# A change to a kernel

A Trainium2 kernel in Tile. Each change is traced through the code before it is run; then its result is given, and at the end why.

## The reference

~~~python
import jax, jax.numpy as jnp
from jax import lax
import numpy as np
D_MODEL = 1024
BATCH = 1
SEQ = 1024
DEPTH = 1
N_SB_HEADS = 8
SB_HEAD_DIM = 64
SB_WIDTH = N_SB_HEADS * SB_HEAD_DIM
POOL_WINDOWS = (2, 4, 8, 16)
N_POOL_GROUPS = len(POOL_WINDOWS)
POOL_GROUP_DIM = 128
POOL_WIDTH = N_POOL_GROUPS * POOL_GROUP_DIM
MIX_WIDTH = SB_WIDTH + POOL_WIDTH
IN_PROJ_WIDTH = 3 * SB_WIDTH + POOL_WIDTH
Q_BLOCK = 128
N_EXPERT_GROUPS = 4
EXPERTS_PER_GROUP = 4
N_EXPERTS = N_EXPERT_GROUPS * EXPERTS_PER_GROUP
TOP_K_IN_GROUP = 2
EXPERT_HIDDEN = 512
DEEPNORM_ALPHA = (2.0 * DEPTH) ** 0.25
DEEPNORM_BETA = (8.0 * DEPTH) ** -0.25
LN_EPS = 1e-5
N_MOD = 6
kernel_name = "hybrid_stickbreak_pool_hmoe_deepnorm_adaln"
def layer_norm(x, gain=None, bias=None):
    xf = x.astype(jnp.float32)
    mu = jnp.mean(xf, axis=-1, keepdims=True)
    var = jnp.mean(jnp.square(xf - mu), axis=-1, keepdims=True)
    y = (xf - mu) * lax.rsqrt(var + LN_EPS)
    if gain is not None:
        y = y * gain.astype(jnp.float32) + bias.astype(jnp.float32)
    return y.astype(x.dtype)
def stick_breaking_attention(q, k, v):
    seq = q.shape[2]
    scale = SB_HEAD_DIM ** -0.5
    outs = []
    for blk in range(seq // Q_BLOCK):
        start = blk * Q_BLOCK
        end = start + Q_BLOCK
        qb = q[:, :, start:end]
        kb = k[:, :, :end]
        vb = v[:, :, :end]
        z = jnp.einsum('bhqd,bhkd->bhqk', qb, kb).astype(jnp.float32) * scale
        q_pos = start + jnp.arange(Q_BLOCK)[:, None]
        k_pos = jnp.arange(end)[None, :]
        causal = k_pos < q_pos
        log_beta = jnp.where(causal, jax.nn.log_sigmoid(z), -jnp.inf)
        log_not_beta = jnp.where(causal, jax.nn.log_sigmoid(-z), 0.0)
        after = lax.cumsum(log_not_beta, axis=3, reverse=True) - log_not_beta
        att = jnp.exp(log_beta + after)
        outs.append(jnp.einsum('bhqk,bhkd->bhqd', att.astype(vb.dtype), vb))
    return jnp.concatenate(outs, axis=2)
def causal_pool_minus_self(xg, window):
    seq = xg.shape[1]
    xf = xg.astype(jnp.float32)
    cs = jnp.cumsum(xf, axis=1)
    lag = jnp.pad(cs, ((0, 0), (window, 0), (0, 0)))[:, :seq]
    count = jnp.minimum(jnp.arange(seq) + 1, window).astype(jnp.float32)
    mean = (cs - lag) / count[None, :, None]
    return (mean - xf).astype(xg.dtype)
def multiscale_pool(p, w_pool, pool_scale):
    b, s, _ = p.shape
    groups = [causal_pool_minus_self(p[..., g * POOL_GROUP_DIM:(g + 1) * POOL_GROUP_DIM], w)
              for g, w in enumerate(POOL_WINDOWS)]
    pooled = jnp.stack(groups, axis=2)
    mixed = jnp.einsum('bsgc,gce->bsge', pooled, w_pool).reshape(b, s, POOL_WIDTH)
    return mixed * pool_scale
def hierarchical_moe(u, w_rg, b_rg, w_re, b_re, w_gate, w_up, w_down):
    t, d = u.shape
    g_logits = (u @ w_rg).astype(jnp.float32) + b_rg.astype(jnp.float32)
    g_prob = jax.nn.softmax(g_logits, axis=-1)
    g_p, g_idx = lax.top_k(g_prob, 1)
    e_logits = ((u @ w_re).astype(jnp.float32) + b_re.astype(jnp.float32)).reshape(
        t, N_EXPERT_GROUPS, EXPERTS_PER_GROUP)
    e_sel = jnp.take_along_axis(e_logits, g_idx[:, :, None], axis=1)[:, 0]
    e_top, e_idx = lax.top_k(e_sel, TOP_K_IN_GROUP)
    e_w = jax.nn.softmax(e_top, axis=-1) * g_p
    expert_id = g_idx * EXPERTS_PER_GROUP + e_idx
    combine = jnp.sum(jax.nn.one_hot(expert_id, N_EXPERTS, dtype=jnp.float32) * e_w[..., None],
                      axis=1)
    y = jnp.zeros((t, d), jnp.float32)
    for e in range(N_EXPERTS):
        h = jax.nn.silu(u @ w_gate[e]) * (u @ w_up[e])
        y = y + combine[:, e:e + 1] * (h @ w_down[e]).astype(jnp.float32)
    return y.astype(u.dtype)
def setup_inputs(seed: int = 0) -> dict:
    key = jax.random.key(seed)
    ks = jax.random.split(key, 20)
    f32 = jnp.float32
    n = lambda k, shape, s: jax.random.normal(k, shape, f32) * s
    d = D_MODEL
    w_in = n(ks[4], (DEPTH, d, IN_PROJ_WIDTH), d ** -0.5)
    v_cols = jnp.zeros((IN_PROJ_WIDTH,), f32).at[2 * SB_WIDTH:3 * SB_WIDTH].set(1.0)
    w_in = w_in * (1.0 + (DEEPNORM_BETA - 1.0) * v_cols)
    return {
        "x": n(ks[0], (BATCH, SEQ, d), 1.0),
        "c": n(ks[1], (BATCH, d), 1.0),
        "w_ada": n(ks[2], (DEPTH, d, N_MOD * d), 0.1 * d ** -0.5),
        "b_ada": n(ks[3], (DEPTH, N_MOD * d), 0.01),
        "w_in": w_in,
        "w_pool": n(ks[5], (DEPTH, N_POOL_GROUPS, POOL_GROUP_DIM, POOL_GROUP_DIM), POOL_GROUP_DIM ** -0.5),
        "pool_scale": 1.0 + n(ks[6], (DEPTH, POOL_WIDTH), 0.05),
        "w_out": n(ks[7], (DEPTH, MIX_WIDTH, d), DEEPNORM_BETA * MIX_WIDTH ** -0.5),
        "ln1_g": 1.0 + n(ks[8], (DEPTH, d), 0.02),
        "ln1_b": n(ks[9], (DEPTH, d), 0.02),
        "w_router_group": n(ks[10], (DEPTH, d, N_EXPERT_GROUPS), d ** -0.5),
        "b_router_group": n(ks[11], (DEPTH, N_EXPERT_GROUPS), 0.01),
        "w_router_expert": n(ks[12], (DEPTH, d, N_EXPERTS), d ** -0.5),
        "b_router_expert": n(ks[13], (DEPTH, N_EXPERTS), 0.01),
        "w_gate": n(ks[14], (DEPTH, N_EXPERTS, d, EXPERT_HIDDEN), d ** -0.5),
        "w_up": n(ks[15], (DEPTH, N_EXPERTS, d, EXPERT_HIDDEN), DEEPNORM_BETA * d ** -0.5),
        "w_down": n(ks[16], (DEPTH, N_EXPERTS, EXPERT_HIDDEN, d), DEEPNORM_BETA * EXPERT_HIDDEN ** -0.5),
        "ln2_g": 1.0 + n(ks[17], (DEPTH, d), 0.02),
        "ln2_b": n(ks[18], (DEPTH, d), 0.02),
    }
def reference(x, c, w_ada, b_ada, w_in, w_pool, pool_scale, w_out, ln1_g, ln1_b,
              w_router_group, b_router_group, w_router_expert, b_router_expert,
              w_gate, w_up, w_down, ln2_g, ln2_b):
    b, s, d = x.shape
    heads = lambda t: t.reshape(b, s, N_SB_HEADS, SB_HEAD_DIM).transpose(0, 2, 1, 3)
    for layer in range(DEPTH):
        mod = jax.nn.silu(c) @ w_ada[layer] + b_ada[layer]
        shift1, scale1, gate1, shift2, scale2, gate2 = [m[:, None, :] for m in jnp.split(mod, N_MOD, axis=-1)]
        u = layer_norm(x) * (1.0 + scale1) + shift1
        proj = u @ w_in[layer]
        q, k, v, p = jnp.split(proj, [SB_WIDTH, 2 * SB_WIDTH, 3 * SB_WIDTH], axis=-1)
        o_sb = stick_breaking_attention(heads(q), heads(k), heads(v))
        o_sb = o_sb.transpose(0, 2, 1, 3).reshape(b, s, SB_WIDTH)
        o_pool = multiscale_pool(p, w_pool[layer], pool_scale[layer])
        mixed = jnp.concatenate([o_sb, o_pool], axis=-1) @ w_out[layer]
        x = layer_norm(DEEPNORM_ALPHA * x + (1.0 + gate1) * mixed, ln1_g[layer], ln1_b[layer])
        u = layer_norm(x) * (1.0 + scale2) + shift2
        y = hierarchical_moe(u.reshape(b * s, d), w_router_group[layer], b_router_group[layer],
                             w_router_expert[layer], b_router_expert[layer],
                             w_gate[layer], w_up[layer], w_down[layer]).reshape(b, s, d)
        x = layer_norm(DEEPNORM_ALPHA * x + (1.0 + gate2) * y, ln2_g[layer], ln2_b[layer])
    return x
_drawn_inputs = setup_inputs
def setup_inputs(seed=0):
    import zlib
    import numpy as np
    out = dict(_drawn_inputs(seed))
    spreads = {}
    factors = {'b_ada': 6.167,
     'pool_scale': 3.402,
     'ln1_g': 24.574,
     'ln1_b': 23.372,
     'b_router_group': 200.0,
     'b_router_expert': 200.0,
     'ln2_g': 23.757,
     'ln2_b': 23.998,
     'w_router_expert': 19.226,
     'w_router_group': 6.523,
     'w_gate': 5.814,
     'w_up': 5.431,
     'w_down': 5.434}
    for name, (base, spread) in spreads.items():
        noise = np.random.default_rng([zlib.crc32(name.encode()), seed]).standard_normal(out[name].shape)
        drawn = base * np.exp(spread * noise) if base else spread * noise
        out[name] = __import__('jax').numpy.asarray(drawn.astype(out[name].dtype))
    for name, factor in factors.items():
        out[name] = (out[name] * factor).astype(out[name].dtype)
    return out
~~~

## The kernel

This version passes the check below. Parts that the changes do not touch are left out, as marked.

~~~python
from contextlib import ExitStack
import numpy as np
import concourse.bass as bass
import concourse.tile as tile
from concourse import mybir
from concourse._compat import with_exitstack
F32 = mybir.dt.float32
F32R = mybir.dt.float32r
BF16 = mybir.dt.bfloat16
I32 = mybir.dt.int32
AF = mybir.ActivationFunctionType
OP = mybir.AluOpType
PSUM = bass.MemoryType.PSUM
DRAM = bass.MemoryType.DRAM
P = 128
S = 1024
D = 1024
NT = S // P
KC = D // P
HD = 64
HB = 64
PICK = (mybir.EngineType.Pool, lambda nc: nc.gpsimd)
HALF = (slice(0, HD), slice(HD, P))
TG = 2
NPAIR = 4
# ... lines 26 to 34 left out
L2 = 1
L4 = 2
NB = 2
PY = 1
PT = 0.0
NFILL = 47
NSB = NFILL - 2
# ... lines 42 to 47 left out
PRE = 0
# ... lines 49 to 55 left out
LS = 800
BS1 = 14
BR1 = 2
BS2 = 16
BR2 = 2
BATCH = ((1, 0), (3, 2), (5, 4), (6, 6), (7, 7))
ADA = (0, 2, 4, 6, 8, 11, 14, 17, 20)
# ... lines 63 to 74 stand in the diff
FL = 2
UP = tuple(range(8))
DN = tuple(range(7, -1, -1))
ORDERS = (UP, UP, DN, DN)
WINDOWS = (2, 4, 8, 16)
def row_bcast(ap, n, off=0):
    return bass.AP(tensor=ap.tensor, offset=ap.offset + off, ap=[[0, P], [1, n]])
@with_exitstack
def hybrid_layer(ctx: ExitStack, tc: tile.TileContext, x, c, w_ada, b_ada, w_qk, w_v, w_p, w_pool,
                 pool_scale, w_out, ln1_g, ln1_b, w_r, b_r, w_moe, ln2_g, ln2_b, eye, out):
    nc = tc.nc
    consts = ctx.enter_context(tc.tile_pool(name="consts", bufs=1))
    dram = ctx.enter_context(tc.tile_pool(name="dram", bufs=1, space=DRAM))
    pss = ExitStack()
    ps = pss.enter_context(tc.tile_pool(name="ps", bufs=2, space=PSUM))
    ybuf = dram.tile([S, D], F32, name="ybuf")
    u2d = dram.tile([S, D], F32, name="u2d")
# ... lines 92 to 96 left out
    ident = consts.tile([P, P], F32, name="ident")
    nc.sync.dma_start(ident, eye)
    tri = consts.tile([P, P], BF16, name="tri")
    nc.vector.tensor_scalar(tri, diff, 0.0, None, op0=OP.is_gt)
    mlim = consts.tile([P, P], F32, name="mlim")
    nc.vector.tensor_scalar(mlim, tri, -0.5, 3.0e38, op0=OP.add, op1=OP.mult)
    zcol = consts.tile([P, 1], F32, name="zcol")
    nc.gpsimd.memset(zcol, 0.0)
# ... lines 105 to 117 left out
    def after(a, b, c=mybir.DependencyClass.NoSync):
        tc.add_manual_dep(b.ins, a.ins.name, mybir.DependencyInfo(c, mybir.DependencyReason.DATA), reason="order")
    def layer_norm_stats(src, st):
# ... lines 121 to 126 left out
        nc.vector.tensor_scalar(rs, mv[:, 1:2], EPS, None, op0=OP.add)
        nc.gpsimd.tensor_tensor(rs, rs, nhalf, op=OP.pow)
        return mv[:, 0:1], rs
    low, attn, ph = ExitStack(), ExitStack(), ExitStack()
    hold = ctx.enter_context(tc.tile_pool(name="hold", bufs=1))
    arena = hold.tile([P, 4, D], F32, name="arena")
    mixT = hold.tile([P, KC, S], F32, name="mixT")
    if True:
        up = ph.enter_context(tc.tile_pool(name="up", side="right", bufs=1))
        uh = up.tile([P, KC, S], F32R, name="uh")
        ul = up.tile([P, KC, S], F32R, name="ul")
        wi = ph.enter_context(tc.tile_pool(name="wi", side="right", bufs=2))
        sgl = [None]
        def load_w(src, raw=None, m="av"):
            raw_first = raw is not None
            if raw is None:
# ... lines 143 to 145 left out
            if m[0] == "a":
                ih = nc.scalar.activation(h, raw, AF.Copy)
                if raw_first and SGA:
                    after(sgl[0], ih)
            elif m[0] == "v":
                nc.vector.tensor_copy(h, raw)
            else:
                nc.gpsimd.tensor_copy(h, raw)
            l = wi.tile([P, KC, P], F32R, name="wl")
            (nc.vector if m[1] == "v" else nc.gpsimd).tensor_sub(l, raw, h)
# ... lines 156 to 167 stand in the diff
            Q[cpair] = qk.tile([P, S], F32, name="q")
# ... lines 169 to 176 stand in the diff
                                           accum_out=mod[:, d:d + 1])
        with ExitStack() as p1:
            wvp = p1.enter_context(tc.tile_pool(name="wvp", side="right", bufs=1))
            wvl = wvp.tile([P, KC, 512], F32R, name="wvl")
            wvh = wvp.tile([P, KC, 512], F32R, name="wvh")
            def v_mm(pv, i, k):
                ts = slice(i * P, (i + 1) * P)
                nc.tensor.matmul(pv, uh[:, k, ts], wvh[:, k], start=k == 0, stop=False)
                nc.tensor.matmul(pv, uh[:, k, ts], wvl[:, k], start=False, stop=False)
                nc.tensor.matmul(pv, ul[:, k, ts], wvh[:, k], start=False, stop=k == KC - 1)
            def half_mm(k, n, zqk, pv):
                cs = slice(n * 512, (n + 1) * 512)
# ... lines 189 to 194 left out
            def modulate(k, n):
                cs = slice(n * 512, (n + 1) * 512)
                s1, h1 = mod[:, 8 + k:9 + k], mod[:, k:k + 1]
                nc.scalar.activation(uh[:, k, cs], xT[:, k, cs], AF.Identity, bias=h1, scale=s1)
                nc.vector.tensor_scalar(xT[:, k, cs], xT[:, k, cs], s1, h1, op0=OP.mult, op1=OP.add)
                (nc.vector if (k, n) in ULV else nc.gpsimd).tensor_sub(ul[:, k, cs], xT[:, k, cs], uh[:, k, cs])
            def accumulators():
                zqk, zv = ps.tile([P, 1024], F32, name="zz"), ps.tile([P, 1024], F32, name="zz")
                return zqk, [ps.tile([P, 512], F32, name="mm") for _ in range(2)] + [zv[:, :512], zv[:, 512:]]
            xT = mixT
            with ExitStack() as p0:
                adap = p0.enter_context(tc.tile_pool(name="adap", bufs=AB))
                st = p0.enter_context(tc.tile_pool(name="st", bufs=3))
# ... lines 208 to 210 left out
                nc.scalar.activation(sc, cc, AF.Sigmoid)
                nc.vector.tensor_mul(sc, sc, cc)
                cb = adap.tile([P, KC, P], F32, name="wada")
                nc.vector.tensor_copy(cb, sc[:, :, None].to_broadcast([P, KC, P]))
                pz = ps.tile([P, 1024], F32, name="zz")
                for k in range(KC):
                    nc.tensor.matmul(pz[:, k * P:(k + 1) * P], cb[:, k], ident, start=True, stop=True)
                if SGD:
                    nc.vector.tensor_copy(sg, pz)
                else:
                    sgl[0] = nc.scalar.activation(sg, pz, AF.Copy)
                def x_tile(i):
                    xt = arena[:, i] if i < 4 else adap.tile([P, D], F32, name="wada")
                    nc.sync.dma_start(xt, x[i * P:(i + 1) * P])
                    mean, rs = layer_norm_stats(xt, st)
                    nb = st.tile([P, 1], F32, name="nb")
                    if XN[i] != "a":
                        nc.vector.tensor_scalar(nb, mean, -1.0, None, op0=OP.mult)
                        eng = nc.gpsimd if XN[i] == "p" else nc.vector
                        eng.tensor_scalar(xt, xt, nb, rs, op0=OP.add, op1=OP.mult)
                    else:
                        nc.vector.tensor_scalar(nb, mean, rs, -1.0, op0=OP.mult, op1=OP.mult)
                        nc.scalar.activation(xt, xt, AF.Identity, bias=nb, scale=rs)
                    for g in range(2):
                        pt = ps.tile([P, 4, P], F32, name="tr")
                        for j in range(4):
                            nc.tensor.transpose(pt[:, j], xt[:, (4 * g + j) * P:(4 * g + j + 1) * P], ident)
                        dst = xT[:, 4 * g:4 * g + 4, i * P:(i + 1) * P]
                        if (i, g) in XD:
                            nc.vector.tensor_copy(dst, pt)
                        else:
                            ev = nc.scalar.activation(dst, pt, AF.Copy)
# ... lines 243 to 255 left out
                for k in range(KC):
# ... lines 257 to 260 left out
                    ada(8 + k, arena[:, k % 4] if k >= 4 else adap.tile([P, D], F32, name="wada"))
                    ada(k, adap.tile([P, D], F32, name="wada"))
# ... lines 263 to 267 left out
                    nc.scalar.activation(wvh[:, k], wvr, AF.Copy)
                    nc.gpsimd.tensor_sub(wvl[:, k], wvr, wvh[:, k])
                    nc.vector.tensor_scalar(mod[:, 8 + k:9 + k], mod[:, 8 + k:9 + k], 1.0, None, op0=OP.add)
# ... lines 271 to 274 left out
            V = ctx.enter_context(tc.tile_pool(name="vp", bufs=1)).tile([P, NPAIR, NT, P], F32, name="V")
            qk0 = low.enter_context(tc.tile_pool(name="qk0", bufs=1))
            qe, ke = new_q(0), new_k(0)
            def evacuate(n, zqk, pv):
                cs = slice(n * 512, (n + 1) * 512)
                qe(zqk[:, :512], cs)
                ke(zqk[:, 512:], cs)
                for i in range(4):
                    nc.scalar.activation(V[:, :, 4 * n + i], pv[i].rearrange("p (c t) -> p c t", c=NPAIR), AF.Copy)
# ... lines 284 to 286 left out
            zqk, pv = accumulators()
            for k in range(KC):
                modulate(k, 1)
                half_mm(k, 1, zqk, pv)
                for d in range(16 + ADA[k], 16 + ADA[k + 1]):
                    ada(d, arena[:, d % 4])
            evacuate(1, zqk, pv)
# ... lines 294 to 384 stand in the diff
            pT = pp.tile([P, S], F32, name="pT")
            wpl = pp.tile([P, P], F32, name="wpl")
            nc.sync.dma_start(wpl, w_pool[:, g])
            yield from proj_steps(wf, lambda p, cs: nc.scalar.activation(pT[:, cs], p, AF.Copy))
            side.append(pool_tail(g, pT, wpl))
        def pool_tail(g, pT, wpl):
            w = WINDOWS[g]
            cur, step = pT, 1
            sa = mixT[:, 4 + g]
            nc.gpsimd.tensor_copy(sa[:, S - 1:], pT[:, S - 1:])
            while step < w:
                n2 = S - step
                for a in range(0, n2, 344):
                    b = min(a + 344, n2)
                    nc.gpsimd.tensor_add(sa[:, a:b], cur[:, a:b], cur[:, a + step:b + step])
                cur = sa
                step *= 2
                yield
            for a in range(0, S, 512):
                cs = slice(a, a + 512)
                b = min(a + 512, S - w)
                nc.gpsimd.tensor_scalar(sa[:, a:b], sa[:, a:b], 1.0 / w, None, op0=OP.mult)
                if b < a + 512:
                    nc.gpsimd.tensor_mul(sa[:, b:S], sa[:, b:S], rcnt[:, 16 - w:])
# ... lines 409 to 411 left out
            for n in range(2):
                cs = slice(n * 512, (n + 1) * 512)
                pm = ps.tile([P, 512], F32, name="mm")
                nc.tensor.matmul(pm, wpl, sa[:, cs], start=True, stop=True)
                nc.scalar.activation(mixT[:, 4 + g, cs], pm, AF.Copy, scale=pscale[:, g:g + 1])
        side = []
        def proj_steps(wf, evac):
            h, l = wf
            for n in range(2):
                cs = slice(n * 512, (n + 1) * 512)
                po = ps.tile([P, 512], F32, name="mm")
# ... lines 423 to 429 left out
        def fillers():
            seq = FILL
            wn = w_first
            for n, f in enumerate(seq):
                wf = wn
                if n + 1 < len(seq):
                    wn = load_f(seq[n + 1])
                if isinstance(f, int):
                    yield from pool_group(f, wf)
# ... lines 439 to 480 stand in the diff
            nc.vector.tensor_scalar(mod[:, a:a + 8], mod[:, a:a + 8], 1.0, None, op0=OP.add)
        nc.vector.tensor_scalar(mod[:, 40:48], mod[:, 40:48], 1.0, None, op0=OP.add)
        pt = ps.tile([P, 512], F32, name="tr")
        nc.tensor.transpose(pt[:32, :P], mod[:, 16:48], ident)
        rowsb = consts.tile([P, P], F32, name="rowsb")
        nc.scalar.activation(rowsb[:32], pt[:32, :P], AF.Copy)
        nc.sync.dma_start(modrow[:], rowsb[:32])
        pps.close()
        ph.close()
    vrow = [V[:, r].rearrange("p n t -> p (n t)") for r in range(NPAIR)]
# ... lines 491 to 493 left out
    p3 = p3s.enter_context(tc.tile_pool(name="p3", side="right", bufs=1))
    wos = ExitStack()
    wo = wos.enter_context(tc.tile_pool(name="wo", side="right", bufs=1))
# ... lines 497 to 500 left out
    def load_wout(ks):
        for k in ks:
            wt = (vrow[0], vrow[1], sg)[k % 3]
            nc.sync.dma_start(wt, w_out[:, k])
            nc.scalar.activation(woh[:, k], wt, AF.Copy)
            (nc.gpsimd if k in WOP else nc.vector).tensor_sub(wol[:, k], wt, woh[:, k])
    load_wout(range(WO[0]))
# ... lines 508 to 530 left out
    L = rt.tile([P, NT, 20], F32, name="L")
# ... lines 532 to 534 left out
    for p, r in enumerate(TURNS):
# ... lines 536 to 540 left out
    for r in range(2):
        nc.gpsimd.iota(tok_i[:, r:r + 1], pattern=[[0, 1]], base=ORDERS[3][NT - 1 - r] * P - NOTOK, channel_multiplier=1)
    nc.vector.tensor_copy(tok, tok_i)
    pay = rt.tile([P, NT, 2, 2], F32, name="pay")
    for n, i in enumerate(ORDERS[3]):
        nc.gpsimd.iota(pay.bitcast(I32)[:, n, :, 0], pattern=[[0, 2]], base=i * P, channel_multiplier=1)
    slot = rt.tile([P, NT, 2], I32, name="slot")
    mcum = rt.tile([P, NT + 1, 16], BF16, name="mcum")
    nc.vector.memset(mcum[:, 0], 0.0)
    rank_of, cntf = L[0:1, 3, :ND], L[0:1, 4, :NE]
    perm, cntp = (L.bitcast(I32)[0:1, r, :ND] for r in (5, 6))
    nc.vector.memset(T, 0.0)
    nc.vector.memset(Ti[:, :, 0], NOTOK)
# ... lines 554 to 561 stand in the diff
        nc.vector.tensor_scalar(var, var, scale, EPS, op0=OP.mult, op1=OP.add)
        nc.gpsimd.tensor_tensor(var, var, nhalf, op=OP.pow)
    def square_sum(xt, nm):
        sq = p3.tile([P, 1], F32, name="sq", bufs=2)
        junk = p3.tile([P, D], BF16, name="junk")
        nc.scalar.activation(junk, xt, AF.Square, bias=nm, accum_out=sq)
        inv_std(sq, 1.0 / D)
        return sq
    def bn_sum(xt):
        bn = p3.tile([P, 2, 6], F32, name="bn")
        for h in range(2):
            nc.vector.bn_stats(bn[:, h], xt[:, h * 512:(h + 1) * 512])
        mv = p3.tile([P, 2], F32, name="mv", bufs=2)
        nc.vector.bn_aggr(mv, bn.rearrange("p a b -> p (a b)"))
        nc.vector.tensor_scalar(mv[:, 0:1], mv[:, 0:1], -1.0, None, op0=OP.mult)
        inv_std(mv[:, 1:2], 1.0)
        return mv[:, 0:1], mv[:, 1:2]
    def affine(xt, nm, rs, g, b, cut, order=lambda *a: None):
        v, p = slice(0, cut), slice(cut, D)
        order("d", nc.vector.scalar_tensor_tensor(xt[:, v], xt[:, v], nm, g[:, v], op0=OP.add, op1=OP.mult))
        nc.vector.scalar_tensor_tensor(xt[:, v], xt[:, v], rs, b[:, v], op0=OP.mult, op1=OP.add)
        order("p", nc.gpsimd.tensor_scalar(xt[:, p], xt[:, p], nm, rs, op0=OP.add, op1=OP.mult))
        nc.gpsimd.tensor_mul(xt[:, p], xt[:, p], g[:, p])
        nc.gpsimd.tensor_add(xt[:, p], xt[:, p], b[:, p])
    def wout_pre(n):
        ts = slice(order[n] * P, (order[n] + 1) * P)
        nc.sync.dma_start(XR[n % 3], x[ts])
        for ks in (slice(0, 3), slice(4, 8)):
            split_mix(n, ks)
    def split_mix(n, ks):
        ts = slice(order[n] * P, (order[n] + 1) * P)
        mh = MH[n % 2]
        nc.scalar.activation(mh[:, ks], mixT[:, ks, ts], AF.Copy)
        nc.vector.tensor_sub(ML[n % 2][:, ks], mixT[:, ks, ts], mh[:, ks])
    def wout_mm(n):
        ts = slice(order[n] * P, (order[n] + 1) * P)
        mh, ml, xt = MH[n % 2], ML[n % 2], XR[n % 3]
        split_mix(n, slice(3, 4))
        if n + 1 < NT:
# ... lines 601 to 604 left out
        hs = p3.tile([P, 2], F32, name="hs", bufs=2)
        ks = (0, 1, 2, 4, 5, 6, 7, 3)
        for h in range(2):
            cs = slice(h * 512, (h + 1) * 512)
            pm = ps.tile([P, 512], F32, name="mm")
            for k in ks:
                nc.tensor.matmul(pm, mh[:, k], woh[:, k, cs], start=k == ks[0], stop=False)
                nc.tensor.matmul(pm, mh[:, k], wol[:, k, cs], start=False, stop=False)
                nc.tensor.matmul(pm, ml[:, k], woh[:, k, cs], start=False, stop=k == ks[-1])
# ... lines 614 to 616 left out
            nc.vector.scalar_tensor_tensor(xt[:, cs], xt[:, cs], ALPHA, pm, op0=OP.mult, op1=OP.add,
                                           accum_out=hs[:, h:h + 1])
            yield
        last = n == NT - 1
        if last:
            nm, rs = bn_sum(xt)
        else:
            nm = p3.tile([P, 1], F32, name="nm", bufs=2)
            nc.vector.tensor_scalar(nm, hs[:, 0:1], hs[:, 1:2], -1.0 / D, op0=OP.add, op1=OP.mult)
            rs = square_sum(xt, nm)
        affine(xt, nm, rs, g1, b1, SPLIT)
        sx = p3.tile([P, 1], F32, name="sx", bufs=2)
        nc.scalar.activation(AX, xt, AF.Copy, scale=ALPHA, accum_out=sx)
        nc.sync.dma_start(ybuf[ts], AX)
        if last:
            nm, rs = bn_sum(xt)
        else:
            nm = p3.tile([P, 1], F32, name="nm", bufs=2)
            nc.vector.tensor_scalar(nm, sx, -1.0 / (D * ALPHA), None, op0=OP.mult)
            rs = square_sum(xt, nm)
        affine(xt, nm, rs, sc2, h2, SPLIT)
        nc.sync.dma_start(u2d[ts], xt)
    turned = []
    def wout_tail(n):
# ... lines 641 to 643 left out
        for g in range(2):
            if n >= NT - 2:
                pt = ps.tile([P, KC, P], F32, name="zz")[:, :4]
            else:
                pt = ps.tile([P, 4, P], F32, name="tr")
# ... lines 649 to 654 left out
        pr = ps.tile([P, 512], F32, name="tr")
# ... lines 656 to 659 left out
        pr2 = ps.tile([P, 512], F32, name="tr")
# ... lines 661 to 665 left out
    def route(j0, j1):
# ... lines 667 to 696 left out
        nc.scalar.activation(gy, gx, AF.Sigmoid, scale=-1.0)
# ... lines 698 to 715 left out
        pr = ps.tile([P, 512], F32, name="tr")
# ... lines 717 to 734 left out
        for j in range(j0, j1):
            for ch in range(2):
# ... lines 737 to 741 left out
                scatters.append(st)
# ... lines 743 to 746 left out
    def rank_experts(m):
        pc = ps.tile([P, 512], F32, name="tr")
        nc.tensor.matmul(pc[:, :16], ones, m, start=True, stop=True)
        key = L[0:1, 0, :ND]
        g = p3.tile([P, D], BF16, name="junk").bitcast(F32)[0:1, :ND * ND].rearrange("p (a b) -> p a b", a=ND)
        full = [1, ND, ND]
        nc.vector.scalar_tensor_tensor(key, pc[0:1, NS:16], 16.0, eidx[0:1, NS:], op0=OP.mult, op1=OP.add)
        nc.vector.tensor_tensor(g, key[:, None, :].to_broadcast(full), key[:, :, None].to_broadcast(full), op=OP.is_gt)
        nc.vector.tensor_reduce(rank_of, g, axis=mybir.AxisListType.X, op=OP.add)
    def by_place(out, v, g):
        full = [1, ND, ND]
        yield nc.vector.tensor_tensor(g, turn_of[:, :, None].to_broadcast(full), rank_of[:, None, :].to_broadcast(full),
                                op=OP.is_equal)
        nc.vector.tensor_mul(g, g, v[:, None, :].to_broadcast(full))
        with nc.allow_low_precision(reason="small integers"):
            nc.vector.tensor_reduce(out, g, axis=mybir.AxisListType.X, op=OP.add)
    placed = []
    def place(pr, junk, MP, M, i):
        t = lambda name, *sh, dt=F32: p3.tile([P, *sh], dt, name=name)
        X = mybir.AxisListType.X
        rank, row, blk, bo = t("rank", 2, dt=I32), t("row", 2, dt=I32), t("blk", 2, dt=I32), t("bo", 2, NT)
        nc.vector.tensor_mul(M, M, pr[:, None, :16].to_broadcast([P, 2, 16]))
        with nc.allow_low_precision(reason="ranks are small integers"):
            nc.vector.tensor_reduce(rank, M, axis=X, op=OP.add)
        nc.vector.tensor_scalar(row, rank, P - 1, None, op0=OP.bitwise_and)
        nc.vector.tensor_scalar(blk, rank, 7, None, op0=OP.logical_shift_right)
        nc.vector.tensor_tensor(bo, row_i[:, None, :NT].to_broadcast([P, 2, NT]),
                                blk[:, :, None].to_broadcast([P, 2, NT]), op=OP.is_equal)
        if not placed:
            placed.append(ps.tile([P, 512], F32, name="mm")[:, :2 * P].rearrange("p (s c) -> p s c", c=2))
        acc = placed[0]
        B = junk[:, P:3 * P].rearrange("p (b c) -> p b c", b=NT)
        hots = ((rowsb, t("hot", NT, 32)), (junk[:, :P], B))
        for ch, (A, B) in enumerate(hots):
            full = [P, NT, 32]
            nc.vector.tensor_tensor(A, row_i, row[:, ch:ch + 1].to_broadcast([P, P]), op=OP.is_equal)
            nc.vector.tensor_mul(B, bo[:, ch, :, None].to_broadcast(full),
                                 MP[:, ch].rearrange("p e c -> p (e c)")[:, None, :].to_broadcast(full))
            nc.tensor.matmul(acc.rearrange("p s c -> p (s c)"), A, B.rearrange("p b c -> p (b c)"),
                             start=ch == 0 and i == FIRST_PLACED, stop=ch == 1 and i == NT - 1)
        if i < NT - 1:
            return
        nc.vector.tensor_add(T[:, :, 1], T[:, :, 1], acc[:, :, 1])
        return nc.vector.tensor_tensor(Ti[:, :, 0], acc[:, :, 0], Ti[:, :, 0], op=OP.add)
    NL, NH = 11, 3
    RAW = [arena[:, 2 * a:2 * a + 2].rearrange("p a (c n) -> p (a c) n", n=512) for a in range(2)]
    RAW += [mixT[:, 2 * a:2 * a + 2].rearrange("p a (c n) -> p (a c) n", n=512) for a in range(4)]
    def load_group(m):
        e, g = divmod(m, NG)
        gs = slice(g * GRP, (g + 1) * GRP)
# ... lines 797 to 804 left out
    queue = []
    def advance_queue(n):
        while n > 0 and queue:
            if next(queue[0], queue) is queue:
                queue.pop(0)
            n -= 1
    pending = []
    def push(n):
        def gen():
            for i, _ in enumerate(wout_mm(n)):
                if i == RB and pending:
                    next(pending.pop(0))
                if n == NT - 1 and i == TB:
                    wout_tail(n - 1)
                yield
            if 1 <= n < NT - 1 or TB > 3:
                wout_tail(n - 1)
# ... lines 822 to 838 stand in the diff
    wos.close()
    attn.close()
    low.close()
    moe = ExitStack()
    ring = moe.enter_context(tc.tile_pool(name="ring", bufs=1))
    RAW += [ring.tile([P, GRP, 512], F32, name=f"raw{i}") for i in range(len(RAW), NL)]
    LR = [ring.tile([P, GRP, 512], F32R, name=f"LR{i}") for i in range(NH)]
# ... lines 846 to 850 left out
    while pending:
        next(pending.pop(0))
    wout_tail(NT - 1)
    ready = next(pending.pop(0))
    pc = ps.tile([P, 512], F32, name="tr")
    nc.tensor.matmul(pc[:, :16], ones, mcum[:, NT], start=True, stop=True)
# ... lines 857 to 862 left out
    nc.vector.tensor_scalar(nblk, cnt, P - 1, None, op0=OP.add)
# ... lines 864 to 866 left out
    ps = ctx.enter_context(tc.tile_pool(name="ps2", bufs=2, space=PSUM))
    act = moe.enter_context(tc.tile_pool(name="act", bufs=2))
# ... lines 869 to 876 left out
    def split_group(s):
        m = NG * (s // NSP) + s % NSP
        r, l, h = RAW[m % NL], LR[s % NH], HR[s % NH]
        for a in range(2):
            cs = slice(2 * a, 2 * a + 2)
            rnd = note("a", nc.scalar.activation(h[:, cs], r[:, cs], AF.Copy))
# ... lines 883 to 896 left out
    def gather(e, b, rows=P):
        return nc.gpsimd.indirect_dma_start(
            out=XG[2 if b else e % 2][:rows], out_offset=None, in_=u2d[:],
            in_offset=bass.IndirectOffsetOnAxis(ap=slots(e, b, rows)[0], axis=0),
            bounds_check=S - 1, oob_is_err=False)
    def prep(e):
        h, l = XA[e % 2]
        for g in range(2):
            pt = ps.tile([P, 4, P], F32, name="tr")
            for j in range(4):
                nc.tensor.transpose(pt[:, j], XG[e % 2][:, (4 * g + j) * P:(4 * g + j + 1) * P], ident)
            gs = slice(4 * g, 4 * g + 4)
            note("a", nc.scalar.activation(h[:, gs], pt, AF.Copy))
            note("d", nc.vector.tensor_sub(l[:, gs], pt, h[:, gs]))
    def prep_tail():
        for g in range(2):
            pt = ps.tile([P, 4, HB], F32, name="tr")
            for j in range(4):
                nc.tensor.transpose(pt[:, j], XG[2][:HB, (4 * g + j) * P:(4 * g + j + 1) * P], ident[:HB, :HB])
            note("a", nc.scalar.activation(xb[:, 4 * g:4 * g + 4], pt, AF.Copy))
    def fold(t, src):
        nc.scalar.activation(t, src[HB:], AF.Copy)
# ... lines 919 to 937 left out
    def fin_rs(i, nm, var):
        rs, nb = mod[:, 16 + i:17 + i], mod[:, 24 + i:25 + i]
# ... lines 940 to 945 left out
        nc.gpsimd.tensor_tensor(nb, nm, rs, op=OP.mult)
# ... lines 947 to 969 left out
    def expert(e, n_e):
# ... lines 971 to 995 left out
        def rest(t):
            if not last:
                return
            if t == 0:
                nc.sync.dma_start(gb[:, 0], row_bcast(ln2_g, D))
                nc.sync.dma_start(gb[:, 1], row_bcast(ln2_b, D))
                for i in range(NT):
                    whole_of_ybuf(nc.sync.dma_start(YT[i], ybuf[i * P:(i + 1) * P]))
            if t == 1:
                for b in range(2):
                    whole_of_ybuf(nc.gpsimd.indirect_dma_start(
                        out=XG[2 if b else e % 2][:cnts[b]], out_offset=None, in_=ybuf[:],
                        in_offset=bass.IndirectOffsetOnAxis(ap=slots(e, b, cnts[b])[0], axis=0),
                        bounds_check=S - 1, oob_is_err=False))
# ... lines 1010 to 1038 left out
        def turn(b, s):
            n = cnts[b]
            pt = ps.tile([P, 2, P], F32, name="tr")
            for j in range(2):
                nc.tensor.transpose(pt[:, j, :n], s[:, j * P:(j + 1) * P], ident[:n, :n])
            hh = act.tile([P, 2, P], F32, name="hh", bufs=4)[:, :, :n]
            note("a", nc.scalar.activation(hh, pt[:, :, :n], AF.Copy))
            hts[b].append(hh)
        pys = [[], []]
        whole = slice(0, 512)
        parts = [((0, whole), (1, whole))] * 2
        def down(b, g):
            for dh in range(2):
                if g == 0:
                    pys[b].append(ps.tile([P, 512], F32, name="mm", bufs=6))
# ... lines 1054 to 1064 left out
        def finish(b):
# ... lines 1066 to 1070 left out
            for (dh, cs), py in zip(parts[b], pys[b]):
                ys = slice(dh * 512 + cs.start, dh * 512 + cs.stop)
                if n == HB:
                    nc.scalar.activation(y[:n, ys], py[HB:], AF.Copy, scale=gate)
                    nc.vector.scalar_tensor_tensor(y[:n, ys], py[:HB], gate, y[:n, ys], op0=OP.mult, op1=OP.add)
                    nc.vector.tensor_mul(y[:n, ys], y[:n, ys], g2row[:n, ys])
                else:
                    nc.vector.scalar_tensor_tensor(y[:n, ys], py[:, cs], gate, g2row[:n, ys], op0=OP.mult, op1=OP.mult)
# ... lines 1079 to 1083 left out
            nc.vector.tensor_scalar(mv[:, 0:1], mv[:, 0:1], -1.0, None, op0=OP.mult)
            nc.vector.tensor_scalar(mv[:, 1:2], mv[:, 1:2], EPS, None, op0=OP.add)
            nc.gpsimd.tensor_tensor(mv[:, 1:2], mv[:, 1:2], nhalf[:n], op=OP.pow)
            affine(y[:n], mv[:, 0:1], mv[:, 1:2], gb[:n, 0], gb[:n, 1], LS)
        def emit(b):
# ... lines 1089 to 1093 left out
            for (dh, cs), py in zip(parts[b], pys[b]):
                ys = slice(dh * 512 + cs.start, dh * 512 + cs.stop)
                if n == HB:
                    nc.scalar.activation(y[:n, ys], py[HB:], AF.Copy, scale=gate)
                    nc.vector.scalar_tensor_tensor(y[:n, ys], py[:HB], gate, y[:n, ys], op0=OP.mult, op1=OP.add)
                    nc.vector.tensor_mul(y[:n, ys], y[:n, ys], g2row[:n, ys])
                else:
                    nc.vector.scalar_tensor_tensor(y[:n, ys], py[:, cs], gate, g2row[:n, ys], op0=OP.mult, op1=OP.mult)
        def send(b):
            n = cnts[b]
            sc = nc.gpsimd.indirect_dma_start(
                out=out if last else ybuf[:], out_offset=bass.IndirectOffsetOnAxis(ap=slots(e, b, n)[0], axis=0),
                in_=ys_[b][:n], in_offset=None, bounds_check=S - 1, oob_is_err=False,
                **({} if last else dict(compute_op=OP.add)))
            for o in stores if last else ():
                after(o, sc, mybir.DependencyClass.Sync)
            for o in sent[-1]:
                after(o, sc, mybir.DependencyClass.Sync)
            for o in prev:
                tc.declare_no_dep(sc.ins, o.ins, reason="tokens of one expert are distinct")
            prev.append(sc)
        rest(0)
        pa0 = gate_up(0)
        a0 = gated(0, pa0)
        rest(1)
        pa1 = gate_up(1, {MT: lambda: turn(0, a0)})
        a1 = gated(0, pa1)
        with tc.If(n_e > P):
            prep_tail()
            pb0 = gate_up_tail(0)
            b0 = gated(1, pb0)
            pb1 = gate_up_tail(1)
            turn(1, b0)
            b1 = gated(1, pb1)
            turn(1, b1)
        newest.clear()
        refill(range(NG * e, NG * e + 4))
        if not last:
            prep(e + 1)
        turn(0, a1)
        down(0, 0)
        down(0, 1)
        new_y(1)
        new_y(0)
        for _ in bulk if last else ():
            pass
# ... lines 1140 to 1148 left out
        sent.append(prev)
# ... lines 1150 to 1161 left out
    for e in range(NE):
        src = cnt[0:1, e:e + 1] if e < NS else cntp[0:1, e - NS:e - NS + 1]
        n_e = nc.values_load(src, min_val=0, max_val=S)
        if e == 0:
            scratch = act.tile([P, D], F32, name="y", bufs=1)[0:1, :2 * ND * ND].rearrange("p (r a b) -> p r a b", r=2, a=ND)
            for r, (o, v) in enumerate(((perm, eidx[0:1, NS:]), (cntp, cntf[:, NS:]))):
                calc = by_place(o, v, scratch[:, r])
                after(ready, next(calc))
                next(calc, None)
        expert(e, n_e)
    def overflow(e, b, done=None):
# ... lines 1173 to 1177 left out
        if done is not None:
            nc.vector.memset(idx[done], NOTOK)
        xo = XG[0]
        nc.gpsimd.indirect_dma_start(out=xo, out_offset=None, in_=u2d[:],
                                     in_offset=bass.IndirectOffsetOnAxis(ap=idx[:, 0:1], axis=0),
                                     bounds_check=S - 1, oob_is_err=False)
# ... lines 1184 to 1186 left out
        for g in range(2):
            pt = ps.tile([P, 4, P], F32, name="tr")
            for j in range(4):
                nc.tensor.transpose(pt[:, j], xo[:, (4 * g + j) * P:(4 * g + j + 1) * P], ident)
            nc.scalar.activation(xf[:, 4 * g:4 * g + 4], pt, AF.Copy)
        hT = XG[1][:, :512].rearrange("p (f t) -> p f t", t=P)
        for half in range(2):
            pg = ps.tile([P, 512], F32, name="mm", bufs=6)
# ... lines 1195 to 1199 left out
            pt = ps.tile([P, 2, P], F32, name="tr")
            for j in range(2):
                nc.tensor.transpose(pt[:, j], sg_[:, j * P:(j + 1) * P], ident)
            nc.scalar.activation(hT[:, 2 * half:2 * half + 2], pt, AF.Copy)
        y = act.tile([P, D], F32, name="y", bufs=1)
        for dh in range(2):
            cs = slice(dh * 512, (dh + 1) * 512)
            py = ps.tile([P, 512], F32, name="mm", bufs=6)
            for f in range(4):
                nc.tensor.matmul(py, hT[:, f], RAW[4 + f // 2][:, 2 * (f % 2) + dh], start=f == 0, stop=f == 3)
            nc.vector.scalar_tensor_tensor(y[:, cs], py, gate, g2row[:, cs], op0=OP.mult, op1=OP.mult)
# ... lines 1211 to 1214 left out
    with tc.If(top > P + HB):
        with tc.For_i(0, NE, 1) as e:
            nb = nc.values_load(nblk[0:1, bass.ds(e, 1)], min_val=0, max_val=NT)
# ... lines 1218 to 1265 left out
def kernel(**inputs):
# ... lines 1267 to 1271 left out
    for name in _INS:
        a = lay[name]
        arrays[f"in_{name}_dram"] = a
        args.append(nc.dram_tensor(f"in_{name}_dram", a.shape, mybir.dt.from_np(a.dtype), kind="ExternalInput").ap())
    args.append(nc.dram_tensor("out_0_dram", (S, D), F32, kind="ExternalOutput").ap())
# ... lines 1277 to 1280 left out
~~~

## The check

Each version is built for the chip and then run in the instruction-level simulator with its race detector on. The run must end, and the outputs must be finite and agree with the reference within bounds. A version can fail by a data race, a semaphore race, a deadlock, NaN or inf, wrong values, a read of memory that it has not written, or a refusal by the build. The simulator fills memory that was never written with NaN and refuses most reads of bytes that still belong to an earlier tile. Tile gives a tile its slot at its first write; tiles of one tag take their slots in the order in which the code first writes them, while other ready work may be reordered; a deadlock over slots is found when the kernel is built.

## Change 1, to the kernel above

~~~diff
--- before.py
+++ after.py
@@ -63,12 +63,12 @@
 AB = 6
 WB = 3
 XA0 = 4
-WO = (0, 3, 6, 8)
+WO = (0, 5, 8)
 WOP = (1, 3, 5, 7)
 WL = (0, 0)
 ULV = ()
 XL = ((), (), (4,), (5,), (6,), (), (7,), ())
-ADA2 = 4
+ADA2 = 2
 FILL = (3, "q1", "k1", 2, "q2", "k2", 1, "q3", 0, "k3")
 FS = 720
 FACT = (1, 3, 4, 5, 6, 7)
@@ -156,12 +156,8 @@
             return h, l
         def evac_q(q):
             return lambda p, cs: nc.scalar.activation(q[:, cs], p, AF.Copy, scale=HD ** -0.5)
-        def evac_k(*kk):
-            def f(p, cs):
-                for k, h, l in zip(kk, HALF, HALF[::-1]):
-                    nc.scalar.activation(k[h, cs], p[h], AF.Copy)
-                    nc.vector.tensor_sub(k[l, cs], p[h], k[h, cs])
-            return f
+        def evac_k(k):
+            return lambda p, cs: nc.scalar.activation(k[:, cs], p, AF.Copy)
         Q, K = {}, {}
         def new_q(cpair):
             qk = qk1 if cpair % 2 else qk0
@@ -169,8 +165,8 @@
             return evac_q(Q[cpair])
         def new_k(cpair):
             qk = qk1 if cpair % 2 else qk0
-            K[cpair] = (qk.tile([P, S], F32R, name="ka"), qk.tile([P, S], F32R, name="kb"))
-            return evac_k(*K[cpair])
+            K[cpair] = qk.tile([P, S], F32, name="k")
+            return evac_k(K[cpair])
         def ada(d, wt):
             nc.sync.dma_start(wt, w_ada[d])
             nc.vector.tensor_tensor_reduce(wt, wt, sg, 1.0, bada[:, d:d + 1], op0=OP.mult, op1=OP.add,
@@ -294,91 +290,63 @@
             w_first = load_f(FILL[0])
         qk1 = low.enter_context(tc.tile_pool(name="qk1", bufs=1))
         ap = attn.enter_context(tc.tile_pool(name="ap", bufs=4))
-        qsp = attn.enter_context(tc.tile_pool(name="qsp", bufs=1))
+        NN = [attn.enter_context(tc.tile_pool(name="n0", bufs=1)).tile([P, 2, S], F32, name="N0")]
         pps = ExitStack()
         pp = pps.enter_context(tc.tile_pool(name="pp", bufs=1))
-        npool = pps.enter_context(tc.tile_pool(name="npool", bufs=NB))
-        QS = []
-        for r in range(2):
-            q = qsp.tile([P, 4, P], F32R, name=f"qs{r}")
-            nc.vector.tensor_copy(q, zcol[:, :, None].to_broadcast([P, 4, P]))
-            QS.append(q)
-        def s0(cp, i):
+        NN.append(pp.tile([P, 2, S], F32, name="N1"))
+        ST = {}
+        def s1(cp, i):
+            nk = S - i * P
             ts = slice(i * P, (i + 1) * P)
-            qs = QS[(cp * NT + i) % 2]
-            q = Q[cp]
-            for hd, r in enumerate(HALF):
-                nc.scalar.activation(qs[r, 2 * hd], q[r, ts], AF.Copy)
-                nc.vector.tensor_sub(qs[r, 2 * hd + 1], q[r, ts], qs[r, 2 * hd])
-                nc.vector.tensor_copy(qs[HALF[1 - hd], 2 * hd], q[r, ts])
-        ST = {}
-        def s1(cp, i, hd):
+            cuts = (0, nk) if nk <= 512 else (0, nk // 2, nk)
+            zs = []
+            for c0, c1 in zip(cuts, cuts[1:]):
+                z = ps.tile([P, 2, 512], F32, name="zz")[:, :, :c1 - c0]
+                for hd, r in enumerate(HALF):
+                    nc.tensor.matmul(z[:, hd], Q[cp][r, ts], K[cp][r, i * P + c0:i * P + c1], start=True, stop=True)
+                zs.append((z, c0, c1))
+            u = units.index((cp, i))
+            ST[cp, i] = zs, arena[:, 2 * (u % 2):2 * (u % 2) + 2], NN[(u + 1) % 2 if u < 3 * NT else 0]
+        def s1b(cp, i):
             nk = S - i * P
-            qs = QS[(cp * NT + i) % 2]
-            kk = K[cp][hd]
-            a = max(0, 512 - nk // 2) if nk > 512 else 0
-            zz = ps.tile([P, 1024], F32, name="zz")[:, a:a + nk]
-            m = min(nk, 512 - a)
-            for c0, c1 in ((0, m), (m, nk)):
-                if c0 < c1:
-                    ks = slice(i * P + c0, i * P + c1)
-                    nc.tensor.matmul(zz[:, c0:c1], qs[:, 2 * hd], kk[:, ks], start=True, stop=False)
-                    nc.tensor.matmul(zz[:, c0:c1], qs[:, 2 * hd + 1], kk[:, ks], start=False, stop=True)
-            t = units.index((cp, i, hd))
-            if t < NSB:
-                E, N = arena[:, t % 4], npool.tile([P, S], F32, name="N")
-            else:
-                E, N = zz, arena[:, t % 4]
-                nc.gpsimd.memset(N[:, 0:1], 0.0)
-            ST[cp, i, hd] = (zz, E, N)
-        def s1b(cp, i, hd):
+            zs, E, N = ST[cp, i]
+            z0 = zs[0][0]
+            nc.vector.tensor_tensor(z0[:, :, :P], z0[:, :, :P], mlim[:, None, :].to_broadcast([P, 2, P]), op=OP.min)
+            for z, c0, c1 in zs:
+                n1 = min(c1, nk - 1)
+                nc.scalar.activation(N[:, :, c0 + 1:n1 + 1], z[:, :, :n1 - c0], AF.Sigmoid, scale=-1.0)
+                nc.scalar.activation(E[:, :, c0:c1], z, AF.Sigmoid)
+        def s2(cp, i):
             nk = S - i * P
-            zz, E, N = ST[cp, i, hd]
-            nc.vector.tensor_tensor(zz[:, :P], zz[:, :P], mlim, op=OP.min)
-            nc.scalar.activation(N[:, 1:nk], zz[:, :nk - 1], AF.Sigmoid, scale=-1.0)
-            nc.scalar.activation(E[:, :nk], zz, AF.Sigmoid)
-        def s2(cp, i, hd):
-            nk = S - i * P
-            zz, E, N = ST[cp, i, hd]
-            nc.vector.tensor_tensor_scan(N[:, 1:nk], N[:, 1:nk], zcol.to_broadcast([P, nk - 1]), 1.0, op0=OP.mult,
-                                         op1=OP.add)
-        def s3(cp, i, hd):
-            nk = S - i * P
-            zz, E, N = ST[cp, i, hd]
-            if E is zz:
-                nc.vector.tensor_mul(N[:, 1:nk], E[:, 1:nk], N[:, 1:nk])
-                ST[cp, i, hd] = (zz, N, N)
-                return
-            cut = max(1, int(nk * PT))
-            if cut > 1:
-                nc.gpsimd.tensor_mul(E[:, 1:cut], E[:, 1:cut], N[:, 1:cut])
-            nc.vector.tensor_mul(E[:, cut:nk], E[:, cut:nk], N[:, cut:nk])
+            zs, E, N = ST[cp, i]
+            for hd in range(2):
+                nc.vector.tensor_tensor_scan(N[:, hd, 1:nk], N[:, hd, 1:nk], zcol.to_broadcast([P, nk - 1]), 1.0,
+                                             op0=OP.mult, op1=OP.add)
+                nc.vector.tensor_mul(E[:, hd, 1:nk], E[:, hd, 1:nk], N[:, hd, 1:nk])
         evn = [0]
-        def s4(cp, i, hd):
+        def s4(cp, i):
             nb = NT - i
-            zz, E, N = ST[cp, i, hd]
-            ATs = []
-            for g in range(0, nb, 4):
-                n = min(4, nb - g)
-                AT = ap.tile([P, 4, P], F32, name="AT", bufs=4)
-                ATs.append(AT)
-                pt = ps.tile([P, 4, P], F32, name="tr")
-                for j in range(n):
-                    nc.tensor.transpose(pt[:, j], E[:, (g + j) * P:(g + j + 1) * P], ident)
-                evn[0] += 1
-                if evn[0] % 2 or cp == NPAIR - 1:
-                    nc.scalar.activation(AT[:, :n], pt[:, :n], AF.Copy)
-                else:
-                    nc.vector.tensor_copy(AT[:, :n], pt[:, :n])
-            ST[cp, i, hd] = ATs
-            if hd == 0:
-                return
+            E = ST.pop((cp, i))[1]
+            ATs = [[], []]
+            for hd in range(2):
+                for g in range(0, nb, 4):
+                    n = min(4, nb - g)
+                    AT = ap.tile([P, 4, P], F32, name="AT", bufs=4)
+                    ATs[hd].append(AT)
+                    pt = ps.tile([P, 4, P], F32, name="tr")
+                    for j in range(n):
+                        nc.tensor.transpose(pt[:, j], E[:, hd, (g + j) * P:(g + j + 1) * P], ident)
+                    evn[0] += 1
+                    if evn[0] % 2 or cp == NPAIR - 1:
+                        nc.scalar.activation(AT[:, :n], pt[:, :n], AF.Copy)
+                    else:
+                        nc.vector.tensor_copy(AT[:, :n], pt[:, :n])
             po = ps.tile([P, 512], F32, name="mm")
             for j in range(nb):
                 for h in range(2):
                     nc.tensor.matmul(po[h * HD:(h + 1) * HD, :P],
                                      V[:, cp, i + j, h * HD:(h + 1) * HD],
-                                     ST[cp, i, h][j // 4][:, j % 4], start=j == 0, stop=j == nb - 1)
+                                     ATs[h][j // 4][:, j % 4], start=j == 0, stop=j == nb - 1)
             nc.vector.tensor_copy(mixT[:, cp, i * P:(i + 1) * P], po[:, :P])
         def pool_group(g, wf):
             w = WINDOWS[g]
@@ -439,42 +407,35 @@
                 else:
                     cp = int(f[1])
                     yield from proj_steps(wf, new_k(cp) if f[0] == "k" else new_q(cp))
-        units = [(cp, i, hd) for cp in range(NPAIR)
-                 for i in ORDERS[cp] for hd in range(2)]
-        def step(t):
-            if t == 0:
-                s0(*units[0][:2])
-            if t < len(units):
-                s1(*units[t])
-            if 0 <= t - L2 < len(units):
-                s2(*units[t - L2])
-                s3(*units[t - L2])
-            if t < len(units):
-                s1b(*units[t])
-                if units[t][2] == 1 and t + 1 < len(units):
-                    s0(*units[t + 1][:2])
-            if 0 <= t - L4 < len(units):
-                s4(*units[t - L4])
+        units = [(cp, i) for cp in range(NPAIR) for i in ORDERS[cp]]
+        def step(u):
+            if u < len(units):
+                s1(*units[u])
+            if 0 < u <= len(units):
+                s2(*units[u - 1])
+            if u < len(units):
+                s1b(*units[u])
         fill = fillers()
-        total = 10 * 48 - PRE
-        nfill = NFILL
-        wsum = sum(NT - units[t][1] + 4 for t in range(nfill))
-        done, acc = 0, 0.0
-        while done < PRE:
-            done += next(fill)
-        done = 0
-        for t in range(nfill):
-            step(t)
-            if t >= ADA2 and 16 + ADA[8] + t - ADA2 < 48:
-                ada(16 + ADA[8] + t - ADA2, mixT[:, 3 - t % 2])
-            if side and next(side[0], side) is side:
-                side.pop(0)
-            acc += (NT - units[t][1] + 4) / wsum * total
+        total = 10 * 48
+        nfill = 3 * NT
+        wsum = sum(NT - units[u][1] + 4 for u in range(nfill))
+        done, acc = 0, 60.0
+        for u in range(nfill):
+            step(u)
+            for r in range(2):
+                d = 16 + ADA[8] + 2 * (u - ADA2) + r
+                if u >= ADA2 and d < 48:
+                    ada(d, mixT[:, 3 - r])
+                if side and next(side[0], side) is side:
+                    side.pop(0)
+            acc += (NT - units[u][1] + 4) / wsum * total
             while done < acc:
                 n = next(fill, None)
                 if n is None:
                     break
                 done += n
+            if u:
+                s4(*units[u - 1])
         for _ in fill:
             pass
         for a in (16, 32):
@@ -554,8 +515,8 @@
     nc.sync.dma_start(table[:].rearrange("(p n) c -> p n c", p=P), T)
     scatters = []
     XR = [vrow[0], vrow[1], Q[2]]
-    MH = [p3.tile([P, KC, P], F32R, name="mh"), K[2][0].rearrange("p (k t) -> p k t", k=KC)]
-    ML = [p3.tile([P, KC, P], F32R, name="ml"), K[2][1].rearrange("p (k t) -> p k t", k=KC)]
+    MH = [p3.tile([P, KC, P], F32R, name=f"mh{r}") for r in range(2)]
+    ML = [p3.tile([P, KC, P], F32R, name="ml"), qk0.tile([P, KC, P], F32R, name="ml1", tag="k")]
     AX = sg
     order = ORDERS[3]
     def inv_std(var, scale):
@@ -822,17 +783,17 @@
             yield 1
         queue.append(gen())
     pushed = 0
-    for t in range(nfill, len(units) + L4):
-        step(t)
-        if t - nfill + 1 < len(WO):
-            load_wout(range(WO[t - nfill], WO[t - nfill + 1]))
-        if t == 6 * NT - 1 + L4:
+    for u in range(nfill, len(units) + 1):
+        step(u)
+        if u - nfill + 1 < len(WO):
+            load_wout(range(WO[u - nfill], WO[u - nfill + 1]))
+        advance_queue(8)
+        s4(*units[u - 1])
+        if u == nfill:
             wout_pre(0)
-        if t - L4 >= 3 * 2 * NT and units[t - L4][2] == 1:
+        else:
             push(pushed)
             pushed += 1
-        if queue:
-            advance_queue(4)
     for m in range(2):
         load_group(m)
     advance_queue(1000)
~~~

### Trace

**1. Hunks in order.**
- Constants: `WO` goes from (0,3,6,8) to (0,5,8), and `ADA2` from 4 to 2.
- `evac_k` and `new_k`: K becomes one F32 [P,S] tile, tag "k", in place of "ka" and "kb".
- Attention body: units become (cp, i) with both heads together. z is [P,2,512] in tag "zz", N is N0 or N1, E is a pair of `arena` rows. `qsp` and `npool` are gone.
- Fill loop: 24 units, two `ada` calls per unit, `acc` starting at 60.
- `MH` and `ML`: two "mh" tiles in p3, and "ml1" in qk0 under tag "k".
- Tail loop: `step`, `load_wout`, `advance_queue(8)`, `s4`, then `wout_pre(0)` or `push`.

**2. PSUM for z.** [P,2,512] F32 is 4096 B, or two banks, the size of the old zz tile. Each `z[:, hd]` starts a bank, and its width is nk/2 ≤ 512, or nk ≤ 512. The two heads use different rows of the array (`r` in `HALF`) but write different banks, so the row-tile collision that the Trainium skill's PSUM page describes does not arise. Unit i=0 takes both zz slots; `s1(u+1)` needs them freed by `s1b(u)`, which the code issues earlier. No slot cycle here.

**3. Index ranges in s1b and s2.** For i=0, nk=1024 and cuts are (0,512,1024). The first trip writes N columns 1..512 from z columns 0..511. The second has n1=1023, so it writes N columns 513..1023 from 511 columns of z. Together they cover 1..1023. For i=7, nk=128: N columns 1..127. The scan and multiply use `1:nk`; N column 0 is never read. `z0[:, :, :P]` fits, since the narrowest first piece is 128 (the split case has at least 320). The min takes one PSUM and one SBUF input, which is legal. E column 0 is left as the plain sigmoid, correctly, as the product before the first key is 1.

**4. N and E lifetimes.** Does N1 outlive `pps.close()`? `NN[(u+1) % 2 if u < 3 * NT else 0]` gives u=22 N1, u=23 N0, u=24 N0. `s2(22)` runs in step 23, before the close, so N1 ends there. At u=24 `s2(23)` precedes `s1b(24)` in code, so N0 is read before it is overwritten. E alternates halves: `s4(u-1)` comes before `s1b(u+1)`, which reuses that half.

**5. Extra ada calls.** d = 36+2(u-2)+r: u=2 gives 36,37 and u=7 gives 46,47, twelve as before. Staging is `mixT[:, 3]` and `mixT[:, 2]`, which attention first writes at u=16. Closed by `cp` being 0 through u=7.

**6. Filler pace.** Weights 12-i sum to 68 per pair, 204 in all; each weight unit is worth 2.353. After u=7 acc is 220, against 144 for k1; after u=15 it is 380, against 288 for k2; leftovers drain before u=24. So each Q and K has its writers ahead of its readers, taking 48 per item as `total = 10 * 48` implies.

Is a bufs=1 slot taken too early? q2 begins at 192, and its first half ends at 216. Acc at u=6 is 208, so the evacuation falls in u=7 after `s1(7)`. q3 begins at 336 with its first half at 360; acc at u=14 is 368. Its evacuation is thus coded before `s1(15)`, the last reader of Q[1]. `s1(15)` needs only a zz slot freed by `s1b(13)`, nothing behind that evacuation. The held "mm" slots delay `s4(13)`, on which `s1(15)` does not depend. Ready work may be reordered, so no cycle follows. The yield counts (423 to 429) are left out.

**7. Space.** Before `pps.close()`: the old N, qs and K bytes were 8+4+16=28 KiB; the new are 16+8=24. Afterwards, N0 8 + K 8 + the extra mh 4 equals the old 4+16. When `ring` opens, p3 keeps 4 KiB more; the total cannot be formed from the printed lines.

**8. MH and ML.** "ml1" takes the slot of K[2], last read by `s1(23)`; its first write is for n=1, later. MH[1] is a tile of its own. `low.close()` follows `advance_queue(1000)`. Sound.

**9. Tail loop, u=24.** `load_wout(range(0,5))` stages k=0..4 through `(vrow[0], vrow[1], sg)[k % 3]`. Then `s4(23)` completes mixT row 2, and `wout_pre(0)` runs `nc.sync.dma_start(XR[n % 3], x[ts])` with n=0. `XR = [vrow[0], vrow[1], Q[2]]`, so the x rows of block 7 land in `vrow[0]`. The split reads mixT rows 0..2 and 4..7, all written.

**10. Tail loop, u=25.** `u - nfill + 1` is 2, below `len(WO)` = 3, so `load_wout(range(5, 8))` runs. k=5 stages in sg, k=6 has 6 % 3 = 0 and stages in `vrow[0]`, and k=7 in `vrow[1]`. Thus `nc.sync.dma_start(wt, w_out[:, k])` for k=6 overwrites the x tile that `wout_pre(0)` put there.

Does anything consume or reload that tile in between? At u=24 no `push` occurs; `push(0)` comes at the end of u=25, after the load. `wout_mm(0)` takes `xt = XR[0]` and computes `xt*ALPHA + pm`. Lines 601 to 604 sit under `if n + 1 < NT`, and the printed lines show no second fetch of tile 0. In the old loop the last load, `range(6, 8)`, ran at t=49 just ahead of `wout_pre(0)` in that same trip, so `vrow[0]` was then free.

**11. Effect.** Tile orders the two writes and the later read as the code gives them, so there is no race: the residual for 128 tokens is w_out's slice 6 instead of x. The bytes are finite. Layer norm, the router and the output of those tokens follow from a wrong residual.

**12. Weighing.** The overwrite of `XR[0]` holds on every schedule. The early Q[3] write and the ring's 4 KiB are only possible troubles. The forecast is that the run should end with finite but wrong values in the first processed token block.

Verdict before the run: it gives wrong values (chance of passing: 4 in 100).

### Result

The version gave wrong values.

~~~text
output 0 (1, 1024, 1024): relative error 3.744e-01 (under 2e-2 is asked for); farthest at (0, 57, 138): -89.10689544677734 for 40.73773956298828
~~~

## Trying a fix

Step 10 holds. Attention reads keys from `i * P` to `S`, so rows are likely reversed: token 57 of (0, 57, 138) is row 966, in block 7, `order[0]`. Step 10 holds. Attention reads keys from `i * P` to `S`, so rows are likely reversed: token 57 of (0, 57, 138) is row 966, in block 7, `order[0]`. A repair can place `wout_pre(0)` after `load_wout(range(5, 8))`; moving it keeps the new `WO`.

~~~diff
--- before.py
+++ after.py
@@ -790,7 +790,7 @@
         advance_queue(8)
         s4(*units[u - 1])
-        if u == nfill:
+        if u == nfill + 1:
             wout_pre(0)
-        else:
+        if u > nfill:
             push(pushed)
             pushed += 1
~~~

In trip 25 slice 6 of `w_out` is now staged and split before the x rows enter `vrow[0]`, and no later `load_wout` reuses that tile. The queued generator first runs in trip 26, after `wout_pre(0)`. No tile or byte is added. An error of 3.744e-01 fits one wholly wrong block of eight, which leaves little room for a second fault, though a smaller one could hide behind it. Chance of passing: 93 in 100.

The patched version passed the check.

The run confirms the order that the patch restores; the patched version was not run on a chip. The patch cures the fault and keeps `WO = (0, 5, 8)`. It gives up one trip of lead: the x load and the first `split_mix` calls for n=0 move from u=24 to u=25. By the printed code, setting `WO = (0, 8)` would also mend it, at the cost of the split loads (not run). The reversed rows remain an inference from left-out host lines.

## Why change 1 failed

Staging tiles carry two names: `vrow[0]` is also `XR[0]`, by the line `XR = [vrow[0], vrow[1], Q[2]]`. The last `load_wout` that stages into it has to stand before `wout_pre(0)` in the code. Before the change both stood in trip t=49, in that order. Tile orders conflicting accesses as written, so it kept the wrong order faithfully, and a chip would compute the same wrong rows (not run).

The trace in hindsight. The forecast of wrong values was right, and by the real cause: step 10 decided it, with the aliasing from step 9. Step 5 is one trip off: attention first writes row 2 of `mixT` in `s4` of unit 16, which is called at u=17, and its conclusion stands. Step 6 rested on 48 per item, taken from `total = 10 * 48` with the yield lines left out; step 7 could not form the ring's total; step 10 assumed that lines 601 to 604 do not fetch tile 0 again. The results settle the space and the slots: the build found space and no slot cycle. They do not give the yield count, and they only agree with the reading of lines 601 to 604. Step 12's two possible troubles stopped neither version; the patched version passed with the fill loop and the p3 tiles untouched. The trace did not place the wrong rows in the output order.

To carry over. When a change re-cuts a staged load over loop trips, list for each staging tile every other name it has and check that no staged load, in the same trip or a later one, writes it between the other name's write and its read.
